# A change to a kernel

A Trainium2 kernel in Tile for eight cores. Each change is traced through the code before it is run; then its result is given, and at the end why.

## The inputs

From the reference program:

~~~python
D_MODEL = 1024
BATCH = 1
SEQ = 512
DEPTH = 1
MIX_WIDTH = D_MODEL
ATT_WIDTH = MIX_WIDTH // 2
RWKV_WIDTH = MIX_WIDTH - ATT_WIDTH
HEAD_DIM = 64
ATT_HEADS = ATT_WIDTH // HEAD_DIM
RWKV_HEAD_SIZE = 64
RWKV_HEADS = RWKV_WIDTH // RWKV_HEAD_SIZE
DILATED_PATTERNS = ((128, 1), (512, 4), (2048, 16))
ATT_BLOCK = 128
D_FF = ((8 * D_MODEL // 3 + 127) // 128) * 128
DECAY_LORA = max(32, int(round(1.8 * RWKV_WIDTH ** 0.5 / 32)) * 32)
ICL_LORA = max(32, int(round(1.8 * RWKV_WIDTH ** 0.5 / 32)) * 32)
GATE_LORA = max(32, int(round(0.6 * RWKV_WIDTH ** 0.8 / 32)) * 32)
IN_SPLITS = (ATT_WIDTH, ATT_WIDTH, ATT_WIDTH, RWKV_WIDTH, RWKV_WIDTH, RWKV_WIDTH, RWKV_WIDTH)
IN_COLS = sum(IN_SPLITS)
FFN_RESIDUAL = 0.5
RMS_EPS = 1e-6
GN_EPS = 64e-5
NEG_INF = -1e30
kernel_name = 'hymba_dilated_rwkv7_macaron'
~~~

The reference program's inputs, by name, type and shape, before any split over the cores:

~~~text
x: bfloat16 [1, 512, 1024]
ffn1_norm: bfloat16 [1, 1024]
ffn1_w_gate: bfloat16 [1, 1024, 2816]
ffn1_w_up: bfloat16 [1, 1024, 2816]
ffn1_w_down: bfloat16 [1, 2816, 1024]
mix_norm: bfloat16 [1, 1024]
w_in: bfloat16 [1, 1024, 3584]
q_norm: bfloat16 [1, 64]
k_norm: bfloat16 [1, 64]
mu_r: bfloat16 [1, 512]
mu_k: bfloat16 [1, 512]
mu_v: bfloat16 [1, 512]
mu_w: bfloat16 [1, 512]
mu_a: bfloat16 [1, 512]
mu_g: bfloat16 [1, 512]
w0: bfloat16 [1, 512]
w1: bfloat16 [1, 512, 32]
w2: bfloat16 [1, 32, 512]
a0: bfloat16 [1, 512]
a1: bfloat16 [1, 512, 32]
a2: bfloat16 [1, 32, 512]
g1: bfloat16 [1, 512, 96]
g2: bfloat16 [1, 96, 512]
k_k: bfloat16 [1, 512]
k_a: bfloat16 [1, 512]
r_k: bfloat16 [1, 8, 64]
ln_x_w: bfloat16 [1, 512]
ln_x_b: bfloat16 [1, 512]
w_out: bfloat16 [1, 1024, 1024]
ffn2_norm: bfloat16 [1, 1024]
ffn2_w_gate: bfloat16 [1, 1024, 2816]
ffn2_w_up: bfloat16 [1, 1024, 2816]
ffn2_w_down: bfloat16 [1, 2816, 1024]
~~~

## The kernel

This version passes the check below.

~~~python
import math
from concourse import bass, mybir
from concourse.masks import make_identity
BF = mybir.dt.bfloat16
F32 = mybir.dt.float32
FR = mybir.dt.float32r
I32 = mybir.dt.int32
ACT = mybir.ActivationFunctionType
OP = mybir.AluOpType
AX = mybir.AxisListType
ALL = ("core_a", "core_b", "hbm")
G = [list(range(8))]
FFT = [(0, 128), (128, 128), (256, 96)]
BIG = ("xhi", "xlo", "hh", "hl", "ha", "xf")
KEEP = ("x1", "MB", "xoT", "ob", "wcr", "dl", "nhalf")
C_DECAY = math.exp(-0.5)
def input_shard_spec():
    s = {}
    for n in ("ffn1_w_gate", "ffn1_w_up", "ffn2_w_gate", "ffn2_w_up"):
        s[n] = (None, None, ALL)
    for n in ("ffn1_w_down", "ffn2_w_down"):
        s[n] = (None, ALL, None)
    for n in ("mu_r", "mu_k", "mu_v", "w0", "a0", "k_k", "k_a", "ln_x_w", "ln_x_b"):
        s[n] = (None, ALL)
    for n in ("w2", "a2", "g2"):
        s[n] = (None, None, ALL)
    s["r_k"] = (None, ALL, None)
    return s
def kernel(tc, ins, outs):
    nc = tc.nc
    pe, ve, se, po, sy = nc.tensor, nc.vector, nc.scalar, nc.gpsimd, nc.sync
    pid = nc.partition_id()
    with tc.sbuf_pool(name="sb", bufs=1) as sb, tc.psum_pool(name="ps", bufs=8) as psp:
        _emit(tc, nc, pe, ve, se, po, sy, pid, sb, psp, ins, outs)
def _emit(tc, nc, pe, ve, se, po, sy, pid, sb, psp, ins, outs):
    cnt = [0]
    def T(shape, dt, name):
        n = 2 if dt == BF else 4
        for d in shape[1:]:
            n *= d
        if name in BIG:
            return sb.tile(list(shape), dt, name=name, tag="w8", bufs=4)
        if name[:2] in ("wg", "wu", "wd"):
            return sb.tile(list(shape), dt, name=name, tag=name[:2], bufs=1)
        if n == 4096:
            return sb.tile(list(shape), dt, name=name, tag="w4", bufs=8)
        if 1024 <= n <= 2080 and name not in KEEP:
            return sb.tile(list(shape), dt, name=name, tag="w2", bufs=33)
        return sb.tile(list(shape), dt, name=name)
    def PS(dt=F32, shape=None):
        cnt[0] += 1
        return psp.tile(shape or [128, 512 if dt != BF else 1024], dt, name="ps%d" % cnt[0], tag="b")
    def f32v(ap):
        return ap.bitcast(F32)
    xt = [T([128, 1024], BF, "xt%d" % i) for i in range(4)]
    prow = T([128, 128], BF, "prow")
    ve.memset(prow[:], 0.0)
    for i in range(4):
        (sy if i % 2 == 0 else se).dma_start(out=xt[i][:], in_=ins["x"][0, i * 128:(i + 1) * 128, :])
    sy.dma_start(out=prow[0:8, :], in_=ins["ffn1_norm"][0].rearrange("(c p) -> c p", p=128))
    wg1 = T([128, 8, 352], BF, "wg1")
    wu1 = T([128, 8, 352], BF, "wu1")
    for h in range(2):
        rs = slice(h * 512, h * 512 + 512)
        sy.dma_start(out=wg1[:, 4 * h:4 * h + 4, :], in_=ins["ffn1_w_gate"][0, rs].rearrange("(c p) f -> p c f", p=128))
        se.dma_start(out=wu1[:, 4 * h:4 * h + 4, :], in_=ins["ffn1_w_up"][0, rs].rearrange("(c p) f -> p c f", p=128))
    sy.dma_start(out=prow[8:16, :], in_=ins["mix_norm"][0].rearrange("(c p) -> c p", p=128))
    sy.dma_start(out=prow[16:24, :], in_=ins["ffn2_norm"][0].rearrange("(c p) -> c p", p=128))
    for j, n in enumerate(("mu_w", "mu_a", "mu_g")):
        sy.dma_start(out=prow[24 + 4 * j:28 + 4 * j, :], in_=ins[n][0].rearrange("(c p) -> c p", p=128))
    sy.dma_start(out=prow[36:37, 0:64], in_=ins["q_norm"][:, :])
    sy.dma_start(out=prow[36:37, 64:128], in_=ins["k_norm"][:, :])
    hv = {}
    for j, n in enumerate(("mu_r", "mu_k", "mu_v", "w0", "a0", "k_k", "k_a", "ln_x_w", "ln_x_b", "r_k")):
        src = ins[n][0] if n == "r_k" else ins[n][:, :]
        sy.dma_start(out=prow[37 + j:38 + j, 0:64], in_=src)
        hv[n] = 37 + j
    sy.dma_start(out=prow[47:48, 64:128], in_=ins["mu_v"][:, :])
    wcr = T([128, 512], BF, "wcr")
    po.dma_start(out=wcr[:], in_=ins["w_in"][0, bass.ds(pid * 128, 128), 3072:3584])
    l1b = T([128, 4, 160], BF, "l1b")
    sy.dma_start(out=l1b[:, :, 0:32], in_=ins["w1"][0].rearrange("(c p) f -> p c f", p=128))
    sy.dma_start(out=l1b[:, :, 32:128], in_=ins["g1"][0].rearrange("(c p) f -> p c f", p=128))
    sy.dma_start(out=l1b[:, :, 128:160], in_=ins["a1"][0].rearrange("(c p) f -> p c f", p=128))
    wd1 = T([128, 3, 1024], BF, "wd1")
    for k, (o, n) in enumerate(FFT):
        sy.dma_start(out=wd1[0:n, k, :], in_=ins["ffn1_w_down"][0, o:o + n, :])
    xo = T([64, 1024], BF, "xo")
    po.dma_start(out=xo[:], in_=ins["x"][0, bass.ds(pid * 64, 64), :])
    wh = T([128, 8, 384], BF, "wh")
    for j, col in enumerate((0, 512, 1024, 2560, 1536, 2048)):
        po.dma_start(out=wh[:, :, j * 64:(j + 1) * 64],
                     in_=ins["w_in"][0, :, bass.ds(pid * 64 + col, 64)].rearrange("(c p) f -> p c f", p=128))
    w2b = T([32, 64], BF, "w2b")
    g2b = T([96, 64], BF, "g2b")
    a2b = T([128, 64], BF, "a2b")
    sy.dma_start(out=w2b[:], in_=ins["w2"][0])
    sy.dma_start(out=g2b[:], in_=ins["g2"][0])
    sy.dma_start(out=a2b[96:128, :], in_=ins["a2"][0])
    wo = T([128, 8, 1024], BF, "wo")
    sy.dma_start(out=wo[0:64], in_=ins["w_out"][0, 0:512].rearrange("(r p) d -> p r d", p=64))
    sy.dma_start(out=wo[64:128], in_=ins["w_out"][0, 512:1024].rearrange("(r p) d -> p r d", p=64))
    wg2 = T([128, 8, 352], BF, "wg2")
    wu2 = T([128, 8, 352], BF, "wu2")
    wd2 = T([128, 3, 1024], BF, "wd2")
    sy.dma_start(out=wg2[:], in_=ins["ffn2_w_gate"][0].rearrange("(c p) f -> p c f", p=128))
    sy.dma_start(out=wu2[:], in_=ins["ffn2_w_up"][0].rearrange("(c p) f -> p c f", p=128))
    for k, (o, n) in enumerate(FFT):
        sy.dma_start(out=wd2[0:n, k, :], in_=ins["ffn2_w_down"][0, o:o + n, :])
    idb = T([128, 128], BF, "idb")
    make_identity(nc, idb[:])
    idf = T([128, 128], F32, "idf")
    make_identity(nc, idf[:])
    nhalf = T([128, 512], F32, "nhalf")
    po.memset(nhalf[:], -0.5)
    onesf = T([128, 128], F32, "onesf")
    ve.memset(onesf[:], 1.0)
    bd = T([128, 128], FR, "bd")
    ve.memset(f32v(bd[:]), 0.0)
    ve.memset(f32v(bd[0:64, 0:64]), 1.0)
    ve.memset(f32v(bd[64:128, 64:128]), 1.0)
    par = T([128, 128], F32, "par")
    gn1 = T([128, 8], F32, "gn1")
    p0 = PS(BF)
    pe.transpose(p0[:, 0:128], prow[:], idb[:])
    ve.tensor_copy(par[:], p0[:, 0:128])
    mixg = par[:, 8:16]
    f2g = par[:, 16:24]
    def col(n, a=0, b=64):
        return par[a:b, hv[n]:hv[n] + 1]
    prow1 = T([8, 128], BF, "prow1")
    se.dma_start(out=prow1[:], in_=ins["ffn1_norm"][0].rearrange("(c p) -> c p", p=128))
    p1 = PS(BF)
    pe.transpose(p1[:, 0:8], prow1[:], idb[0:8, 0:8])
    ve.tensor_copy(gn1[:], p1[:, 0:8])
    xhi = T([128, 8, 512], BF, "xhi")
    xlo = T([128, 8, 512], BF, "xlo")
    for c in range(8):
        pt = PS(BF)
        for i in range(4):
            pe.transpose(pt[:, i * 128:(i + 1) * 128], xt[i][:, c * 128:(c + 1) * 128], idb[:])
        se.activation(xhi[:, c, :], pt[:, 0:512], ACT.Copy, scale=gn1[:, c:c + 1])
        ve.scalar_tensor_tensor(xlo[:, c, :], pt[:, 0:512], gn1[:, c:c + 1], xhi[:, c, :], OP.mult, OP.subtract)
    ss = T([128, 4], F32, "ss")
    sqj = T([128, 1024], F32, "sqj")
    for i in range(4):
        se.activation(sqj[:], xt[i][:], ACT.Square, accum_out=ss[:, i:i + 1])
    rst = T([128, 4], F32, "rst")
    ve.tensor_scalar(rst[:], ss[:], 1.0 / 1024, 1e-6, OP.mult, OP.add)
    po.tensor_tensor(rst[:], rst[:], nhalf[:, 0:4], OP.pow)
    dg = T([128, 4, 128], F32, "dg")
    prb = PS()
    for i in range(4):
        ve.tensor_scalar(dg[:, i, :], idf[:], rst[:, i:i + 1], None, OP.mult)
        pe.matmul(prb[:, i * 128:(i + 1) * 128], onesf[:], dg[:, i, :], start=True, stop=True)
    rb = T([128, 512], F32, "rb")
    se.copy(rb[:], prb[:])
    ahi = [T([128, 512], BF, "ahi%d" % k) for k in range(3)]
    alo = [T([128, 512], BF, "alo%d" % k) for k in range(3)]
    for k, (o, n) in enumerate(FFT):
        pg, pu = PS(), PS()
        for c in range(8):
            pe.matmul(pg[0:n, :], wg1[:, c, o:o + n], xhi[:, c, :], start=c == 0, stop=False)
            pe.matmul(pg[0:n, :], wg1[:, c, o:o + n], xlo[:, c, :], start=False, stop=c == 7)
        for c in range(8):
            pe.matmul(pu[0:n, :], wu1[:, c, o:o + n], xhi[:, c, :], start=c == 0, stop=False)
            pe.matmul(pu[0:n, :], wu1[:, c, o:o + n], xlo[:, c, :], start=False, stop=c == 7)
        gs = T([128, 512], F32, "gs%d" % k)
        th = T([128, 512], F32, "th%d" % k)
        us = T([128, 512], F32, "us%d" % k)
        ve.tensor_tensor(gs[0:n], pg[0:n, :], rb[0:n], OP.mult)
        se.activation(th[0:n], gs[0:n], ACT.Tanh, scale=0.5)
        ve.tensor_tensor(us[0:n], pu[0:n, :], rb[0:n], OP.mult)
        ve.scalar_tensor_tensor(gs[0:n], th[0:n], 1.0, gs[0:n], OP.add, OP.mult)
        ve.tensor_tensor(us[0:n], gs[0:n], us[0:n], OP.mult)
        se.copy(ahi[k][0:n], us[0:n])
        ve.tensor_tensor(alo[k][0:n], us[0:n], ahi[k][0:n], OP.subtract)
    xoT = T([128, 8, 64], F32, "xoT")
    pxo = PS(BF)
    for c in range(8):
        pe.transpose(pxo[:, c * 64:(c + 1) * 64], xo[:, c * 128:(c + 1) * 128], idb[0:64, 0:64])
    ve.tensor_copy(xoT[:].rearrange("p c t -> p (c t)"), pxo[:, 0:512])
    omu = T([128, 12], F32, "omu")
    ve.tensor_scalar(omu[:], par[:, 24:36], -1.0, 1.0, OP.mult, OP.add)
    wct = T([128, 4, 128], F32, "wct")
    pw = PS(BF)
    for c in range(4):
        pe.transpose(pw[:, c * 128:(c + 1) * 128], wcr[:, c * 128:(c + 1) * 128], idb[:])
    se.copy(wct[:].rearrange("p c d -> p (c d)"), pw[:, 0:512])
    cr = T([128, 4, 320], F32, "cr")
    for c in range(4):
        for (lo, hi, mu, da, db) in ((0, 32, 0, 0, 32), (32, 128, 8, 64, 192), (128, 160, 4, 160, 288)):
            w = hi - lo
            po.tensor_scalar(cr[:, c, da:da + w], l1b[:, c, lo:hi], omu[:, mu + c:mu + c + 1], None, OP.mult)
            po.tensor_scalar(cr[:, c, db:db + w], l1b[:, c, lo:hi], par[:, 24 + mu + c:25 + mu + c], None, OP.mult)
    pc = PS()
    for c in range(4):
        pe.matmul(pc[:, 0:320], wct[:, c, :], cr[:, c, :], start=c == 0, stop=c == 3)
    cmy = T([128, 384], BF, "cmy")
    call = T([128, 8, 384], BF, "call")
    se.copy(cmy[:, 0:64], pc[:, 0:64])
    ve.tensor_tensor(cmy[:, 64:128], pc[:, 0:64], cmy[:, 0:64], OP.subtract)
    se.copy(cmy[:, 128:384], pc[:, 64:320])
    with tc.collective(replica_groups=G, shared_outs=[call[:]], sems=1) as cc:
        (s0,) = cc.sems
        inc = cc.remote_dma_broadcast_einops(call[:], cmy[:], remote_sem=s0, repeat="R p f -> S p R f")
        cc.wait_inc(s0, inc, acquire=[call[:]])
    ys = [T([128, 8, 2, 64], F32, "ys%d" % i) for i in range(4)]
    yr = [T([128, 8, 2, 64], F32, "yr%d" % i) for i in range(4)]
    x1 = T([128, 8, 64], F32, "x1")
    with tc.collective(replica_groups=G, shared_outs=[t[:] for t in yr], sems=4) as cc:
        for i in range(4):
            for mm in range(2):
                m = 2 * i + mm
                pd = PS()
                for k, (o, n) in enumerate(FFT):
                    pe.matmul(pd[:], wd1[0:n, k, m * 128:(m + 1) * 128], ahi[k][0:n], start=k == 0, stop=False)
                    pe.matmul(pd[:], wd1[0:n, k, m * 128:(m + 1) * 128], alo[k][0:n], start=False, stop=k == 2)
                if mm == 0:
                    se.copy(ys[i][:, :, mm, :], pd[:].rearrange("p (s t) -> p s t", t=64))
                else:
                    ve.tensor_copy(ys[i][:, :, mm, :], pd[:].rearrange("p (s t) -> p s t", t=64))
            inc = cc.remote_dma_broadcast_einops(yr[i][:].rearrange("p r m t -> p r (m t)"),
                                                 ys[i][:].rearrange("p r m t -> p r (m t)"),
                                                 remote_sem=cc.sems[i], rearrange="R p S c -> S p R c")
        for i in range(4):
            cc.wait_inc(cc.sems[i], inc, acquire=[yr[i][:]])
    for i in range(4):
        xs = T([128, 128], F32, "xs%d" % i)
        ve.tensor_reduce(xs[:], yr[i][:].rearrange("p r m t -> p (m t) r"), AX.X, OP.add)
        ve.scalar_tensor_tensor(x1[:, 2 * i:2 * i + 2, :].rearrange("p c t -> p (c t)"), xs[:], 0.25,
                                xoT[:, 2 * i:2 * i + 2, :].rearrange("p c t -> p (c t)"), OP.mult, OP.add)
    def norm(src, gain, name):
        sq = T([128, 8, 64], F32, name + "sq")
        se.activation(sq[:], src[:], ACT.Square)
        s1 = T([128, 64], F32, name + "s1")
        ve.tensor_reduce(s1[:], sq[:].rearrange("p c t -> p t c"), AX.X, OP.add)
        pn = PS()
        pe.matmul(pn[:, 0:64], onesf[:], s1[:], start=True, stop=True)
        rr_ = T([128, 64], F32, name + "rr")
        ve.tensor_scalar(rr_[:], pn[:, 0:64], 1.0 / 1024, 1e-6, OP.mult, OP.add)
        po.tensor_tensor(rr_[:], rr_[:], nhalf[:, 0:64], OP.pow)
        xg = T([128, 8, 64], F32, name + "xg")
        po.tensor_tensor(xg[:], src[:], gain.unsqueeze(2).to_broadcast([128, 8, 64]), OP.mult)
        h = T([128, 8, 64], F32, name + "h")
        ve.tensor_tensor(h[:], xg[:], rr_[:].unsqueeze(1).to_broadcast([128, 8, 64]), OP.mult)
        return h
    h2 = norm(x1, mixg, "n2")
    h2h = T([128, 512], BF, "h2h")
    h2l = T([128, 512], BF, "h2l")
    se.copy(h2h[:], h2[:].rearrange("p c t -> p (c t)"))
    ve.tensor_tensor(h2l[:], h2[:].rearrange("p c t -> p (c t)"), h2h[:], OP.subtract)
    hh = T([128, 8, 8, 64], BF, "hh")
    hl = T([128, 8, 8, 64], BF, "hl")
    with tc.collective(replica_groups=G, shared_outs=[hh[:], hl[:]], sems=2) as cc:
        inc = cc.remote_dma_broadcast_einops(hh[:].rearrange("p r c t -> p r (c t)"), h2h[:], remote_sem=cc.sems[0], repeat="R p f -> S p R f")
        inc = cc.remote_dma_broadcast_einops(hl[:].rearrange("p r c t -> p r (c t)"), h2l[:], remote_sem=cc.sems[1], repeat="R p f -> S p R f")
        cc.wait_inc(cc.sems[0], inc, acquire=[hh[:]])
        cc.wait_inc(cc.sems[1], inc, acquire=[hl[:]])
    def proj(wfun, lo=False, lowfun=None):
        p = PS()
        for c in range(8):
            pe.matmul(p[:], wfun(c), hh[:, :, c, :], start=c == 0, stop=(c == 7 and not lo))
        if lo:
            for c in range(8):
                pe.matmul(p[:], wfun(c), hl[:, :, c, :], start=False, stop=c == 7)
        return p
    p_w = proj(lambda c: call[:, c, 0:128], lo=True)
    p_bs = proj(lambda c: call[:, c, 256:384])
    p_as = proj(lambda c: call[:, c, 128:256])
    p_rk = proj(lambda c: wh[:, c, 256:384])
    p_v = proj(lambda c: wh[:, c, 128:256])
    p_qk = proj(lambda c: wh[:, c, 0:128])
    wsb = T([128, 513], F32, "wsb")
    ve.memset(wsb[:, 0:1], 0.0)
    se.copy(wsb[:, 1:513], p_w[:])
    z1 = T([32, 512], F32, "z1")
    z2 = T([32, 512], F32, "z2")
    ve.tensor_tensor(z1[:], p_w[0:32, :], wsb[32:64, 0:512], OP.add)
    ve.tensor_tensor(z2[:], p_w[64:96, :], wsb[96:128, 0:512], OP.add)
    ve.tensor_tensor(z1[:], z1[:], z2[:], OP.add)
    tw = T([32, 512], BF, "tw")
    se.activation(tw[:], z1[:], ACT.Tanh)
    bsb = T([128, 513], F32, "bsb")
    ve.memset(bsb[:, 0:1], 0.0)
    se.copy(bsb[:, 1:513], p_bs[:])
    zga = T([128, 512], FR, "zga")
    ve.tensor_tensor(zga[:], p_as[:], bsb[:, 0:512], OP.add)
    pz = PS()
    pe.matmul(pz[0:64, :], w2b[:], tw[:], start=True, stop=True)
    a2r = T([128, 64], FR, "a2r")
    ve.tensor_copy(a2r[96:128], a2b[96:128])
    pa = PS()
    pe.matmul(pa[0:64, :], a2r[96:128], zga[96:128], start=True, stop=True)
    sgt = T([96, 512], F32, "sgt")
    sg = T([96, 512], BF, "sg")
    se.activation(sgt[:], f32v(zga[0:96]), ACT.Tanh, scale=0.5)
    po.tensor_scalar(sg[:], sgt[:], 0.5, 0.5, OP.mult, OP.add)
    pgt = PS()
    pe.matmul(pgt[0:64, :], g2b[:], sg[:], start=True, stop=True)
    hw0 = T([64, 2], F32, "hw0")
    ve.tensor_scalar(hw0[:, 0:2], par[0:64, hv["w0"]:hv["w0"] + 2], 0.5, None, OP.mult)
    ld = T([64, 512], F32, "ld")
    se.activation(ld[:], pz[0:64, :], ACT.Tanh, scale=0.5, bias=hw0[:, 0:1])
    ve.tensor_scalar(ld[:], ld[:], -0.5 * C_DECAY, -0.5 * C_DECAY, OP.mult, OP.add)
    av = T([64, 512], F32, "av")
    se.activation(av[:], pa[0:64, :], ACT.Tanh, scale=0.5, bias=hw0[:, 1:2])
    ve.tensor_scalar(av[:], av[:], 0.5, 0.5, OP.mult, OP.add)
    gT = T([64, 512], F32, "gT")
    se.copy(gT[:], pgt[0:64, :])
    msk0 = T([64, 8, 64], F32, "msk0")
    po.memset(msk0[:], 1.0)
    po.memset(msk0[:, :, 0:1], 0.0)
    L = T([64, 512], F32, "L")
    ve.tensor_tensor_scan(L[:], msk0[:].rearrange("p c t -> p (c t)"), ld[:], 0.0, OP.mult, OP.add)
    eL = T([64, 8, 65], F32, "eL")
    enL = T([64, 512], F32, "enL")
    po.memset(eL[:, :, 0:1], 1.0)
    se.activation(eL[:, :, 1:65], L[:].rearrange("p (c t) -> p c t", t=64), ACT.Exp)
    se.activation(enL[:], L[:], ACT.Exp, scale=-1.0)
    om = T([128, 3], F32, "om")
    ve.tensor_scalar(om[:, :], par[:, 37:40], -1.0, 1.0, OP.mult, OP.add)
    omv = T([128, 1], F32, "omv")
    ve.tensor_scalar(omv[:], par[:, 47:48], -1.0, 1.0, OP.mult, OP.add)
    def shifted(p, a, mu, omu_, name, musrc):
        cur = T([64, 513], F32, name + "c")
        po.memset(cur[:, 0:1], 0.0)
        se.copy(cur[:, 1:513], p[a:a + 64, :])
        df = T([64, 512], F32, name + "d")
        ve.tensor_tensor(df[:], cur[:, 0:512], cur[:, 1:513], OP.subtract)
        o = T([64, 512], F32, name)
        ve.scalar_tensor_tensor(o[:], df[:], mu, cur[:, 1:513], OP.mult, OP.add)
        return o
    kT = shifted(p_rk, 64, col("mu_k"), None, "kT", None)
    rT = shifted(p_rk, 0, col("mu_r"), None, "rT", None)
    vT = shifted(p_v, 64, col("mu_v"), None, "vT", None)
    kk = T([64, 512], F32, "kk")
    ve.tensor_scalar(kk[:], kT[:], col("k_k"), None, OP.mult)
    kks = T([64, 512], FR, "kks")
    se.activation(kks[:], kk[:], ACT.Square)
    pk = PS()
    pe.matmul(pk[0:64, :], bd[0:64, 0:64], kks[:], start=True, stop=True)
    nk = T([64, 512], F32, "nk")
    ve.tensor_scalar(nk[:], pk[0:64, :], 1e-24, None, OP.max)
    po.tensor_tensor(nk[:], nk[:], nhalf[0:64], OP.pow)
    ve.tensor_tensor(kk[:], kk[:], nk[:], OP.mult)
    oka = T([64, 1], F32, "oka")
    ve.tensor_scalar(oka[:], col("k_a"), -1.0, 1.0, OP.mult, OP.add)
    k2 = T([64, 512], F32, "k2")
    ve.tensor_scalar(k2[:], av[:], col("k_a"), oka[:], OP.mult, OP.add)
    ve.tensor_tensor(k2[:], k2[:], kT[:], OP.mult)
    bv = T([64, 512], F32, "bv")
    po.tensor_tensor(bv[:], kk[:], av[:], OP.mult)
    eLp = eL[:, :, 0:64]
    eLc = eL[:, :, 1:65]
    def c3(ap):
        return ap.rearrange("p (c t) -> p c t", t=64)
    At = T([64, 512], FR, "At")
    Bt = T([64, 512], FR, "Bt")
    Kt = T([64, 512], FR, "Kt")
    Rt = T([64, 512], FR, "Rt")
    ve.scalar_tensor_tensor(c3(At[:]), c3(kk[:]), -1.0, eLp, OP.mult, OP.mult)
    ve.tensor_tensor(Bt[:], bv[:], enL[:], OP.mult)
    ve.tensor_tensor(Kt[:], k2[:], enL[:], OP.mult)
    ve.tensor_tensor(c3(Rt[:]), c3(rT[:]), eLc, OP.mult)
    Bh = T([64, 512], F32, "Bh")
    Kh = T([64, 512], F32, "Kh")
    eLend = eL[:, :, 64:65].to_broadcast([64, 8, 64])
    po.tensor_tensor(c3(Bh[:]), c3(f32v(Bt[:])), eLend, OP.mult)
    po.tensor_tensor(c3(Kh[:]), c3(f32v(Kt[:])), eLend, OP.mult)
    mU = T([128, 128], F32, "mU")
    mUi = T([128, 128], F32, "mUi")
    mL = T([128, 128], F32, "mL")
    for m_, pat, cm, base, in ((mU, [[1, 128]], -1, -1), (mUi, [[1, 128]], -1, 0), (mL, [[-1, 128]], 1, -1)):
        po.memset(m_[:], 0.0)
        po.memset(m_[0:64, 0:64], 1.0)
        po.memset(m_[64:128, 64:128], 1.0)
        po.affine_select(m_[:], m_[:], pat, OP.is_ge, 0.0, base, cm)
    Am = T([128, 4, 64], FR, "Am")
    Bm = T([128, 4, 64], FR, "Bm")
    Km = T([128, 4, 64], FR, "Km")
    Vm = T([128, 4, 64], FR, "Vm")
    for n_, (src, dst) in enumerate(((f32v(At[:]), Am), (Bh[:], Bm), (Kh[:], Km), (vT[:], Vm))):
        pt = PS()
        for i in range(4):
            pe.transpose(pt[:, i * 64:(i + 1) * 64], src[:, i * 128:(i + 1) * 128], idf[0:64, 0:64])
        (se.copy if n_ % 2 else ve.tensor_copy)(dst[:].rearrange("p a b -> p (a b)"), pt[:, 0:256])
    def score(l, r, mask, name):
        p = PS()
        for i in range(4):
            s = slice(i * 128, (i + 1) * 128)
            pe.matmul(p[:, s], l[:, s], r[:, s], start=True, stop=True)
        t = T([128, 4, 128], FR, name)
        ve.tensor_tensor(t[:], p[:].rearrange("p (a b) -> p a b", b=128), mask[:].unsqueeze(1).to_broadcast([128, 4, 128]), OP.mult)
        return t
    U = score(Bt, At, mU, "U0")
    Tm = score(At, Bt, mL, "T0")
    AK = score(Kt, At, mU, "AK")
    RB = score(Bt, Rt, mUi, "RB")
    RK = score(Kt, Rt, mUi, "RK")
    Z = T([128, 4, 128], FR, "Z0")
    px = PS()
    for i in range(4):
        pe.matmul(px[:, i * 64:(i + 1) * 64], AK[:, i, :], Vm[:, i, :], start=True, stop=True)
    se.copy(Z[:, :, 64:128], px[:, 0:256].rearrange("p (a b) -> p a b", b=64))
    ve.tensor_copy(Z[:, :, 0:64], f32v(Am[:]))
    for it in range(6):
        last = it == 5
        pz_ = PS()
        for i in range(4):
            pe.matmul(pz_[:, i * 128:(i + 1) * 128], U[:, i, :], Z[:, i, :], start=True, stop=True)
        if not last:
            pu_, pt_ = PS(), PS()
            for i in range(4):
                pe.matmul(pu_[:, i * 128:(i + 1) * 128], Tm[:, i, :], U[:, i, :], start=True, stop=True)
            for i in range(4):
                pe.matmul(pt_[:, i * 128:(i + 1) * 128], U[:, i, :], Tm[:, i, :], start=True, stop=True)
            U2 = T([128, 4, 128], FR, "U%d" % (it + 1))
            se.copy(U2[:].rearrange("p a b -> p (a b)"), pu_[:])
            if it < 4:
                T2 = T([128, 4, 128], FR, "T%d" % (it + 1))
                se.copy(T2[:].rearrange("p a b -> p (a b)"), pt_[:])
        Z2 = T([128, 4, 128], FR, "Z%d" % (it + 1))
        ve.tensor_tensor(Z2[:].rearrange("p a b -> p (a b)"), pz_[:], f32v(Z[:]).rearrange("p a b -> p (a b)"), OP.add)
        Z = Z2
        if not last:
            U = U2
            if it < 4:
                Tm = T2
    pG, pN = [PS(), PS()], [PS(), PS()]
    for c in range(8):
        i, h = c // 2, c % 2
        cs = slice(i * 64, (i + 1) * 64)
        hs = slice(h * 64, h * 64 + 64)
        pe.matmul(pG[h][0:64, cs], Z[hs, i, 0:64], Bm[hs, i, :], start=True, stop=True)
        pe.matmul(pN[h][0:64, cs], Bm[hs, i, :], Z[hs, i, 64:128], start=True, stop=False)
        pe.matmul(pN[h][0:64, cs], Km[hs, i, :], Vm[hs, i, :], start=False, stop=True)
    Dg = T([64, 8, 64], F32, "Dg")
    po.tensor_tensor(Dg[:], idf[0:64, 0:64].unsqueeze(1).to_broadcast([64, 8, 64]), eLend, OP.mult)
    Gs = T([64, 8, 64], FR, "Gs")
    Ns = T([64, 8, 64], F32, "Ns")
    for h in range(2):
        hv_ = "p (i h) t -> p i h t"
        ve.tensor_tensor(Gs[:].rearrange(hv_, h=2)[:, :, h, :], pG[h][0:64, 0:256].rearrange("p (c t) -> p c t", t=64),
                         Dg[:].rearrange(hv_, h=2)[:, :, h, :], OP.add)
        se.copy(Ns[:].rearrange(hv_, h=2)[:, :, h, :], pN[h][0:64, 0:256].rearrange("p (c t) -> p c t", t=64))
    pR = PS()
    for i in range(4):
        pe.matmul(pR[0:64, i * 128:(i + 1) * 128], Z[:, i, 0:64], RB[:, i, :], start=True, stop=True)
    Rb = T([64, 512], FR, "Rb")
    ve.tensor_tensor(Rb[:], pR[0:64, :], f32v(Rt[:]), OP.add)
    pY = PS()
    for i in range(4):
        s = slice(i * 128, (i + 1) * 128)
        pe.matmul(pY[0:64, s], Z[:, i, 64:128], RB[:, i, :], start=i == 0, stop=False, skip_group_check=True)
        pe.matmul(pY[0:64, s], Vm[:, i, :], RK[:, i, :], start=False, stop=False, skip_group_check=True)
    S = T([64, 64], FR, "S1")
    ve.tensor_copy(S[:], Ns[:, 0, :])
    for c in range(1, 8):
        cs = slice(c * 64, (c + 1) * 64)
        if c < 7:
            pS = PS()
            pe.matmul(pS[0:64, 0:64], Gs[:, c, :], S[:], start=True, stop=True)
            S2 = T([64, 64], FR, "S%d" % (c + 1))
            ve.tensor_tensor(S2[:], pS[0:64, 0:64], Ns[:, c, :], OP.add)
        pe.matmul(pY[0:64, cs], S[:], Rb[:, cs], start=False, stop=c == 7, skip_group_check=True)
        S = S2
    ob = T([128, 512], BF, "ob")
    y = T([64, 512], FR, "y")
    se.copy(y[:], pY[0:64, :])
    pm = PS()
    pe.matmul(pm[0:64, :], bd[0:64, 0:64], y[:], start=True, stop=True)
    yc = T([64, 512], F32, "yc")
    ve.scalar_tensor_tensor(yc[:], pm[0:64, :], -1.0 / 64, f32v(y[:]), OP.mult, OP.add)
    ysq = T([64, 512], FR, "ysq")
    se.activation(ysq[:], yc[:], ACT.Square)
    pv = PS()
    pe.matmul(pv[0:64, :], bd[0:64, 0:64], ysq[:], start=True, stop=True)
    rv_ = T([64, 512], F32, "rv_")
    ve.tensor_scalar(rv_[:], pv[0:64, :], 1.0 / 64, 64e-5, OP.mult, OP.add)
    po.tensor_tensor(rv_[:], rv_[:], nhalf[0:64], OP.pow)
    ve.tensor_tensor(yc[:], yc[:], rv_[:], OP.mult)
    bn = T([64, 512], FR, "bn")
    ve.scalar_tensor_tensor(bn[:], rT[:], col("r_k"), k2[:], OP.mult, OP.mult)
    pb = PS()
    pe.matmul(pb[0:64, :], bd[0:64, 0:64], bn[:], start=True, stop=True)
    bo = T([64, 512], F32, "bo")
    ve.tensor_tensor(bo[:], pb[0:64, :], vT[:], OP.mult)
    ve.tensor_scalar(bo[:], bo[:], col("ln_x_b"), None, OP.add)
    ve.scalar_tensor_tensor(yc[:], yc[:], col("ln_x_w"), bo[:], OP.mult, OP.add)
    ve.tensor_tensor(ob[64:128, :], yc[:], gT[:], OP.mult)
    dl = T([128, 512], I32, "dl")
    po.iota(dl[:], [[-1, 512]], 384, 1)
    df_ = T([128, 512], F32, "df_")
    ve.tensor_copy(df_[:], dl[:])
    c_a = T([128, 512], F32, "c_a")
    c_b = T([128, 512], F32, "c_b")
    MB = T([128, 512], F32, "MB")
    di = T([128, 512], I32, "di")
    ve.tensor_scalar(di[:], dl[:], 3, None, OP.bitwise_and)
    ve.tensor_scalar(c_a[:], di[:], 0.0, None, OP.is_equal)
    ve.tensor_scalar(di[:], dl[:], 15, None, OP.bitwise_and)
    ve.tensor_scalar(c_b[:], di[:], 0.0, None, OP.is_equal)
    ve.tensor_tensor(c_a[:], c_a[:], c_b[:], OP.add)
    ve.scalar_tensor_tensor(c_a[:], df_[:], 128.0, c_a[:], OP.is_le, OP.add)
    ve.scalar_tensor_tensor(c_a[:], df_[:], 0.0, c_a[:], OP.is_ge, OP.mult)
    ve.tensor_scalar(MB[:], c_a[:], 0.0, -1e30, OP.is_equal, OP.mult)
    ve.tensor_scalar(c_b[:], c_a[:], 2.0, math.log(2.0), OP.is_equal, OP.mult)
    ve.tensor_tensor(MB[:], MB[:], c_b[:], OP.add)
    ve.tensor_scalar(c_b[:], c_a[:], 3.0, math.log(3.0), OP.is_equal, OP.mult)
    ve.tensor_tensor(MB[:], MB[:], c_b[:], OP.add)
    qsq = T([128, 512], FR, "qsq")
    se.activation(qsq[:], p_qk[:], ACT.Square)
    pq = PS()
    pe.matmul(pq[:], bd[:], qsq[:], start=True, stop=True)
    rq = T([128, 512], F32, "rq")
    ve.tensor_scalar(rq[:], pq[:], 1.0 / 64, 1e-6, OP.mult, OP.add)
    po.tensor_tensor(rq[:], rq[:], nhalf[:], OP.pow)
    qn = T([64, 512], FR, "qn")
    kn = T([64, 512], FR, "kn")
    qg = T([64, 1], F32, "qg")
    ve.tensor_scalar(qg[:], par[0:64, 36:37], 0.125, None, OP.mult)
    ve.scalar_tensor_tensor(qn[:], p_qk[0:64, :], qg[:], rq[0:64], OP.mult, OP.mult)
    ve.scalar_tensor_tensor(kn[:], p_qk[64:128, :], par[64:128, 36:37], rq[64:128], OP.mult, OP.mult)
    avT = T([64, 512], BF, "avT")
    se.copy(avT[:], p_v[0:64, :])
    aV = T([128, 4, 64], BF, "aV")
    pt = PS(BF)
    for i in range(4):
        pe.transpose(pt[:, i * 64:(i + 1) * 64], avT[:, i * 128:(i + 1) * 128], idb[0:64, 0:64])
    se.copy(aV[:].rearrange("p a b -> p (a b)"), pt[:, 0:256])
    nmx = T([128, 4], F32, "nmx")
    den = T([128, 4], F32, "den")
    pO = PS()
    for b in range(4):
        n = (b + 1) * 128
        p = PS()
        pe.matmul(p[:, 0:n], qn[:, b * 128:(b + 1) * 128], kn[:, 0:n], start=True, stop=True)
        sm = T([128, 512], F32, "sm%d" % b)
        ve.tensor_tensor(sm[:, 0:n], p[:, 0:n], MB[:, 384 - 128 * b:512], OP.add)
        ve.tensor_reduce(nmx[:, b:b + 1], sm[:, 0:n], AX.X, OP.max, negate=True)
        pe_ = T([128, 512], BF, "pe%d" % b)
        se.activation(pe_[:, 0:n], sm[:, 0:n], ACT.Exp, bias=nmx[:, b:b + 1], accum_out=den[:, b:b + 1])
        rd = T([128, 1], F32, "rd%d" % b)
        ve.reciprocal(rd[:], den[:, b:b + 1])
        ve.tensor_scalar(pe_[:, 0:n], pe_[:, 0:n], rd[:], None, OP.mult)
        ptp = PS(BF)
        for j in range(b + 1):
            pe.transpose(ptp[:, j * 128:(j + 1) * 128], pe_[:, j * 128:(j + 1) * 128], idb[:])
        pT = T([128, 4, 128], BF, "pT%d" % b)
        se.copy(pT[:, 0:b + 1, :].rearrange("p a b -> p (a b)"), ptp[:, 0:n])
        for j in range(b + 1):
            pe.matmul(pO[0:64, b * 128:(b + 1) * 128], aV[:, j, :], pT[:, j, :], start=j == 0, stop=j == b)
    ve.tensor_copy(ob[0:64, :], pO[0:64, :])
    orv = T([128, 8, 64], BF, "orv")
    with tc.collective(replica_groups=G, shared_outs=[orv[:]], sems=1) as cc:
        inc = cc.remote_dma_broadcast_einops(orv[:], ob[:].rearrange("p (s t) -> p s t", t=64), remote_sem=cc.sems[0], rearrange="R p S t -> S p R t")
        cc.wait_inc(cc.sems[0], inc, acquire=[orv[:]])
    px2 = PS()
    for m in range(8):
        for r in range(8):
            pe.matmul(px2[:, m * 64:(m + 1) * 64], wo[:, r, m * 128:(m + 1) * 128], orv[:, r, :], start=r == 0, stop=r == 7)
    x2 = T([128, 8, 64], F32, "x2")
    ve.tensor_tensor(x2[:].rearrange("p c t -> p (c t)"), px2[:], x1[:].rearrange("p c t -> p (c t)"), OP.add)
    h3 = norm(x2, f2g, "n3")
    h3b = T([128, 512], BF, "h3b")
    se.copy(h3b[:], h3[:].rearrange("p c t -> p (c t)"))
    ha = T([128, 8, 8, 64], BF, "ha")
    with tc.collective(replica_groups=G, shared_outs=[ha[:]], sems=1) as cc:
        inc = cc.remote_dma_broadcast_einops(ha[:].rearrange("p r c t -> p r (c t)"), h3b[:], remote_sem=cc.sems[0], repeat="R p f -> S p R f")
        cc.wait_inc(cc.sems[0], inc, acquire=[ha[:]])
    x2b = T([128, 8, 64], BF, "x2b")
    po.tensor_copy(x2b[:], x2[:])
    pxt = PS(BF)
    for c in range(8):
        a = 64 * (c // 4)
        pe.transpose(pxt[a:a + 64, (c % 4) * 128:(c % 4 + 1) * 128], x2b[:, c, :], idb[:])
    x2t = T([128, 512], F32, "x2t")
    se.copy(x2t[:], pxt[:, 0:512])
    act = [T([128, 4, 8, 16], BF, "act%d" % k) for k in range(3)]
    for k, (o, n) in enumerate(FFT):
        pg, pu = PS(), PS()
        for c in range(8):
            pe.matmul(pg[0:n, :], wg2[:, c, o:o + n], ha[:, :, c, :], start=c == 0, stop=c == 7)
        for c in range(8):
            pe.matmul(pu[0:n, :], wu2[:, c, o:o + n], ha[:, :, c, :], start=c == 0, stop=c == 7)
        th = T([128, 512], F32, "th2%d" % k)
        se.activation(th[0:n], pg[0:n, :], ACT.Tanh, scale=0.5)
        ve.scalar_tensor_tensor(th[0:n], th[0:n], 1.0, pg[0:n, :], OP.add, OP.mult)
        sj = "p (s q j) -> p s q j"
        ve.tensor_tensor(act[k][0:n].rearrange("p q s j -> p s q j"), th[0:n].rearrange(sj, s=8, q=4), pu[0:n, :].rearrange(sj, s=8, q=4), OP.mult)
    sel = T([128, 4, 64], BF, "sel")
    for jt in range(4):
        po.memset(sel[:, jt, :], 0.0)
    self_ = T([128, 16], F32, "self_")
    ve.tensor_reduce(self_[:], idb[:].rearrange("p (r j) -> p j r", j=16), AX.X, OP.add)
    for jt in range(4):
        po.tensor_copy(sel[:, jt, jt * 16:(jt + 1) * 16], self_[:])
    y2 = [T([128, 1024], BF, "y2%d" % j) for j in range(4)]
    y2r = [T([128, 1024], BF, "y2r%d" % j) for j in range(4)]
    pf = PS()
    with tc.collective(replica_groups=G, shared_outs=[t[:] for t in y2r], sems=4) as cc:
        for jt in range(4):
            for h in range(2):
                pd = PS()
                for k, (o, n) in enumerate(FFT):
                    pe.matmul(pd[:], act[k][0:n, jt].rearrange("p s j -> p (s j)"), wd2[0:n, k, h * 512:(h + 1) * 512], start=k == 0, stop=k == 2)
                if h == 0:
                    se.copy(y2[jt][:, 0:512], pd[:])
                else:
                    ve.tensor_copy(y2[jt][:, 512:1024], pd[:])
            inc = cc.remote_dma_broadcast_einops(y2r[jt][:], y2[jt][:], remote_sem=cc.sems[jt], rearrange="R (S j) f -> S (R j) f")
        for jt in range(4):
            cc.wait_inc(cc.sems[jt], inc, acquire=[y2r[jt][:]])
    for jt in range(4):
        for h in range(2):
            pe.matmul(pf[h * 64:(h + 1) * 64, :], sel[:, jt, :], y2r[jt][:, h * 512:(h + 1) * 512], start=jt == 0, stop=jt == 3, skip_group_check=True)
    x3 = T([128, 512], BF, "x3")
    ve.scalar_tensor_tensor(x3[:], pf[:], 0.25, x2t[:], OP.mult, OP.add)
    xf = T([128, 8, 512], BF, "xf")
    with tc.collective(replica_groups=G, shared_outs=[xf[:]], sems=1) as cc:
        inc = cc.remote_dma_broadcast_einops(xf[:], x3[:], remote_sem=cc.sems[0], repeat="R p f -> S p R f")
        cc.wait_inc(cc.sems[0], inc, acquire=[xf[:]])
    ov = outs[0][0].rearrange("(r t) d -> t r d", t=64)
    sy.dma_start(out=ov[:, :, 0:512], in_=xf[0:64])
    se.dma_start(out=ov[:, :, 512:1024], in_=xf[64:128])
~~~

## The check

Each version is built for the chip and then run in the instruction-level simulator with its race detector on. The run must end, and the outputs must be finite and agree with the reference within bounds. A version can fail by a data race, a semaphore race, a deadlock, NaN or inf, wrong values, a read of memory that it has not written, or a refusal by the build. The simulator fills memory that was never written with NaN and refuses most reads of bytes that still belong to an earlier tile. Tile gives a tile its slot at its first write; tiles of one tag take their slots in the order in which the code first writes them, while other ready work may be reordered; a deadlock over slots is found when the kernel is built. The race detector takes semaphore waits and drains, with what follows from them, as order. Queue order serves between TensorE's matmuls and transposes, except in the row-tile case below; on another engine it does not order a compute instruction's write after an earlier compute instruction's read, whatever the distance. It also counts as data races, when nothing orders them, two engines on one PSUM bank and 32-partition quadrant, reads included; two matmuls from different row tiles of one tiling mode into one bank and quadrant; and two Pool instructions in which different Q7 cores both read or both write the same 16 partitions, the cores being counted from each operand's start partition. A wait on an engine's compute instruction covers its earlier compute instructions. Most reads of SBUF or PSUM bytes last written under another tensor's name are refused, padding included.

## Change 1, to the kernel above

~~~diff
--- before.py
+++ after.py
@@ -52,6 +52,18 @@
         return psp.tile(shape or [128, 512 if dt != BF else 1024], dt, name="ps%d" % cnt[0], tag="b")
     def f32v(ap):
         return ap.bitcast(F32)
+    def rsqrt(ap, src, scale, eps):
+        se.activation(ap, src, ACT.Ln, scale=scale, bias=cst[0:ap.shape[0], eps:eps + 1])
+        se.activation(ap, ap, ACT.Exp, scale=-0.5)
+    def sigm(ap, src, scale=-1.0, bias=0.0):
+        se.activation(ap, src, ACT.Exp, scale=scale, bias=bias)
+        ve.tensor_scalar(ap, ap, 1e30, 1.0, OP.min, OP.add)
+        ve.reciprocal(ap, ap)
+    cst = T([128, 4], F32, "cst")
+    ve.memset(cst[:, 0:1], 1e-6)
+    ve.memset(cst[:, 1:2], 64e-5)
+    ve.memset(cst[:, 2:3], 0.0)
+    junk = T([128, 1], F32, "junk")
     xt = [T([128, 1024], BF, "xt%d" % i) for i in range(4)]
     prow = T([128, 128], BF, "prow")
     ve.memset(prow[:], 0.0)
@@ -111,8 +123,6 @@
     make_identity(nc, idb[:])
     idf = T([128, 128], F32, "idf")
     make_identity(nc, idf[:])
-    nhalf = T([128, 512], F32, "nhalf")
-    po.memset(nhalf[:], -0.5)
     onesf = T([128, 128], F32, "onesf")
     ve.memset(onesf[:], 1.0)
     bd = T([128, 128], FR, "bd")
@@ -146,8 +156,7 @@
     for i in range(4):
         se.activation(sqj[:], xt[i][:], ACT.Square, accum_out=ss[:, i:i + 1])
     rst = T([128, 4], F32, "rst")
-    ve.tensor_scalar(rst[:], ss[:], 1.0 / 1024, 1e-6, OP.mult, OP.add)
-    po.tensor_tensor(rst[:], rst[:], nhalf[:, 0:4], OP.pow)
+    rsqrt(rst[:], ss[:], 1.0 / 1024, 0)
     dg = T([128, 4, 128], F32, "dg")
     prb = PS()
     for i in range(4):
@@ -175,6 +184,7 @@
         ve.tensor_tensor(us[0:n], gs[0:n], us[0:n], OP.mult)
         se.copy(ahi[k][0:n], us[0:n])
         ve.tensor_tensor(alo[k][0:n], us[0:n], ahi[k][0:n], OP.subtract)
+    se.activation(junk[:], cst[:, 0:1], ACT.Ln)
     xoT = T([128, 8, 64], F32, "xoT")
     pxo = PS(BF)
     for c in range(8):
@@ -238,8 +248,7 @@
         pn = PS()
         pe.matmul(pn[:, 0:64], onesf[:], s1[:], start=True, stop=True)
         rr_ = T([128, 64], F32, name + "rr")
-        ve.tensor_scalar(rr_[:], pn[:, 0:64], 1.0 / 1024, 1e-6, OP.mult, OP.add)
-        po.tensor_tensor(rr_[:], rr_[:], nhalf[:, 0:64], OP.pow)
+        rsqrt(rr_[:], pn[:, 0:64], 1.0 / 1024, 0)
         xg = T([128, 8, 64], F32, name + "xg")
         po.tensor_tensor(xg[:], src[:], gain.unsqueeze(2).to_broadcast([128, 8, 64]), OP.mult)
         h = T([128, 8, 64], F32, name + "h")
@@ -280,7 +289,8 @@
     ve.tensor_tensor(z2[:], p_w[64:96, :], wsb[96:128, 0:512], OP.add)
     ve.tensor_tensor(z1[:], z1[:], z2[:], OP.add)
     tw = T([32, 512], BF, "tw")
-    se.activation(tw[:], z1[:], ACT.Tanh)
+    sigm(z1[:], z1[:], 2.0)
+    ve.tensor_scalar(tw[:], z1[:], -2.0, 1.0, OP.mult, OP.add)
     bsb = T([128, 513], F32, "bsb")
     ve.memset(bsb[:, 0:1], 0.0)
     se.copy(bsb[:, 1:513], p_bs[:])
@@ -294,18 +304,18 @@
     pe.matmul(pa[0:64, :], a2r[96:128], zga[96:128], start=True, stop=True)
     sgt = T([96, 512], F32, "sgt")
     sg = T([96, 512], BF, "sg")
-    se.activation(sgt[:], f32v(zga[0:96]), ACT.Tanh, scale=0.5)
-    po.tensor_scalar(sg[:], sgt[:], 0.5, 0.5, OP.mult, OP.add)
+    se.activation(sgt[:], f32v(zga[0:96]), ACT.Exp, scale=-1.0)
+    ve.tensor_scalar(sgt[:], sgt[:], 1e30, 1.0, OP.min, OP.add)
+    with nc.allow_low_precision(reason="bf16 matmul operand"):
+        ve.reciprocal(sg[:], sgt[:])
     pgt = PS()
     pe.matmul(pgt[0:64, :], g2b[:], sg[:], start=True, stop=True)
     hw0 = T([64, 2], F32, "hw0")
-    ve.tensor_scalar(hw0[:, 0:2], par[0:64, hv["w0"]:hv["w0"] + 2], 0.5, None, OP.mult)
+    ve.tensor_scalar(hw0[:, 0:2], par[0:64, hv["w0"]:hv["w0"] + 2], -1.0, None, OP.mult)
     ld = T([64, 512], F32, "ld")
-    se.activation(ld[:], pz[0:64, :], ACT.Tanh, scale=0.5, bias=hw0[:, 0:1])
-    ve.tensor_scalar(ld[:], ld[:], -0.5 * C_DECAY, -0.5 * C_DECAY, OP.mult, OP.add)
+    sigm(ld[:], pz[0:64, :], -1.0, hw0[:, 0:1])
     av = T([64, 512], F32, "av")
-    se.activation(av[:], pa[0:64, :], ACT.Tanh, scale=0.5, bias=hw0[:, 1:2])
-    ve.tensor_scalar(av[:], av[:], 0.5, 0.5, OP.mult, OP.add)
+    sigm(av[:], pa[0:64, :], -1.0, hw0[:, 1:2])
     gT = T([64, 512], F32, "gT")
     se.copy(gT[:], pgt[0:64, :])
     msk0 = T([64, 8, 64], F32, "msk0")
@@ -316,8 +326,8 @@
     eL = T([64, 8, 65], F32, "eL")
     enL = T([64, 512], F32, "enL")
     po.memset(eL[:, :, 0:1], 1.0)
-    se.activation(eL[:, :, 1:65], L[:].rearrange("p (c t) -> p c t", t=64), ACT.Exp)
-    se.activation(enL[:], L[:], ACT.Exp, scale=-1.0)
+    se.activation(eL[:, :, 1:65], L[:].rearrange("p (c t) -> p c t", t=64), ACT.Exp, scale=-C_DECAY)
+    se.activation(enL[:], L[:], ACT.Exp, scale=C_DECAY)
     om = T([128, 3], F32, "om")
     ve.tensor_scalar(om[:, :], par[:, 37:40], -1.0, 1.0, OP.mult, OP.add)
     omv = T([128, 1], F32, "omv")
@@ -342,7 +352,7 @@
     pe.matmul(pk[0:64, :], bd[0:64, 0:64], kks[:], start=True, stop=True)
     nk = T([64, 512], F32, "nk")
     ve.tensor_scalar(nk[:], pk[0:64, :], 1e-24, None, OP.max)
-    po.tensor_tensor(nk[:], nk[:], nhalf[0:64], OP.pow)
+    rsqrt(nk[:], nk[:], 1.0, 2)
     ve.tensor_tensor(kk[:], kk[:], nk[:], OP.mult)
     oka = T([64, 1], F32, "oka")
     ve.tensor_scalar(oka[:], col("k_a"), -1.0, 1.0, OP.mult, OP.add)
@@ -477,8 +487,7 @@
     pv = PS()
     pe.matmul(pv[0:64, :], bd[0:64, 0:64], ysq[:], start=True, stop=True)
     rv_ = T([64, 512], F32, "rv_")
-    ve.tensor_scalar(rv_[:], pv[0:64, :], 1.0 / 64, 64e-5, OP.mult, OP.add)
-    po.tensor_tensor(rv_[:], rv_[:], nhalf[0:64], OP.pow)
+    rsqrt(rv_[:], pv[0:64, :], 1.0 / 64, 1)
     ve.tensor_tensor(yc[:], yc[:], rv_[:], OP.mult)
     bn = T([64, 512], FR, "bn")
     ve.scalar_tensor_tensor(bn[:], rT[:], col("r_k"), k2[:], OP.mult, OP.mult)
@@ -514,8 +523,7 @@
     pq = PS()
     pe.matmul(pq[:], bd[:], qsq[:], start=True, stop=True)
     rq = T([128, 512], F32, "rq")
-    ve.tensor_scalar(rq[:], pq[:], 1.0 / 64, 1e-6, OP.mult, OP.add)
-    po.tensor_tensor(rq[:], rq[:], nhalf[:], OP.pow)
+    rsqrt(rq[:], pq[:], 1.0 / 64, 0)
     qn = T([64, 512], FR, "qn")
     kn = T([64, 512], FR, "kn")
     qg = T([64, 1], F32, "qg")
~~~

### Trace

1. The diff, hunk by hunk.
 - New helpers `rsqrt` (two ScalarE ops) and `sigm` (ScalarE Exp, VectorE min/add, VectorE reciprocal); new tiles `cst` [128,4] F32 with columns 0 to 2 memset, and `junk` [128,1].
 - `nhalf` and its Pool memset go.
 - `rst` goes through `rsqrt`, column 0.
 - A dummy `ACT.Ln` into `junk` after the FFN1 loop.
 - `rr_` in `norm` through `rsqrt`, reading PSUM `pn[:, 0:64]` on ScalarE.
 - `tw` from `sigm(z1, z1, 2.0)` and an affine.
 - `sg` by Exp, min/add, reciprocal into bf16; `hw0` scaled by -1; `ld` and `av` by `sigm`.
 - `eL`, `enL` take scales -C_DECAY and C_DECAY.
 - `nk`, `rv_`, `rq` through `rsqrt`, columns 2, 1, 0.
 No semaphores, collectives or matmuls are touched.

2. Is any use of `nhalf` left? The old readers were `rst` (0:4), `rr_` (0:64), `nk` (0:64 partitions), `rv_` and `rq`. All five lines are removed by the diff. The string in `KEEP` is only a name. Closed.

3. Who writes `cst` before each read? The bias is `cst[0:ap.shape[0], eps:eps + 1]`, with eps 0, 1 or 2. `ve.memset(cst[:, 0:1], 1e-6)`, `[:, 1:2]` with 64e-5 and `[:, 2:3]` with 0.0 cover 128 partitions each. Column 3 stays NaN, but no call gives eps = 3, and the dummy reads column 0. Row counts: rst 128, rr_ 128, nk 64, rv_ 64, rq 128, matching the source rows. `rsqrt` names `cst` as a closure variable; its first call, at `rst`, comes long after the assignment. Closed by those memsets.

4. Are the `rsqrt` values right? Exp(-0.5·Ln(scale·s + eps)) is (scale·s + eps)^-0.5. For rst: 1/1024 and 1e-6, as before; rr_: the same; rv_: 1/64 and 64e-5; rq: 1/64 and 1e-6. For nk: `ve.tensor_scalar(nk[:], pk[0:64, :], 1e-24, None, OP.max)` remains, so Ln sees at least 1e-24, about -55.3, and Exp gives at most 1e12, finite. The Trainium skill on ScalarE gives func(scale·in + bias) with a per-partition bias pointer, so the form is legal. Sums of squares plus a positive eps keep Ln away from zero and negatives elsewhere.

5. Is the in-place pair in `rsqrt` ordered? The second op reads and writes `ap` right after the first writes it on the same ScalarE queue. That queue alone would not make the read safe. All these tiles are tracked pool tiles outside any critical section, so the RAW is recorded and a wait is generated. The same tracking covers `sigm`, where ScalarE writes, VectorE rewrites, and `ve.reciprocal(ap, ap)` reads again. No custom semaphore steps around it.

6. Does the dummy harm? `se.activation(junk[:], cst[:, 0:1], ACT.Ln)` computes ln(1e-6) = -13.8 and nothing reads it. `junk` has its own tag (4 bytes, below 1024), so it takes no w2 slot. Closed.

7. tanh through `sigm`: z1 becomes 1/(1 + min(e^{2z},1e30)); `tw` = 1 - 2·that. At z = 0: 1 - 2·0.5 = 0. At large z: 1. At very negative z: 1 - 2 = -1. This equals tanh. Cancellation near zero costs roughly an fp32 rounding at 1, or up to some 1e-5 with the chip's Exp fit; `tw` then goes to bf16 and into a decay LoRA, so the absolute error stays small. z1 keeps [32,512] F32 and has no later reader.

8. The sigmoids. `hw0` is -w0 and -a0 (rows 40 and 41, adjacent in `hv`). `sigm(ld[:], pz[0:64, :], -1.0, hw0[:, 0:1])` gives exp(-(pz + w0)), then 1/(1+·), the sigmoid. The old ld was -0.5C·tanh(·/2) - 0.5C = -C·sigmoid; the new ld lacks the factor -C. Is that made good everywhere? The only reader of `ld` is the scan into `L`, linear with mask multipliers, so L_old = -C·L_new. The readers of `L` are eL and enL: exp(-C·L_new) = exp(L_old), exp(C·L_new) = exp(-L_old). Both compensated. At t = 63 in a chunk, L_new ≤ 64 and C = 0.6065, so enL ≤ e^38.8, the same range as before. `av` was 0.5 + 0.5 tanh, the same sigmoid, also equal.

9. `sg`: Exp of -zga over 96 partitions, min 1e30, add 1, reciprocal to bf16: sigmoid, as before. The clamp turns an Exp overflow into 1e30, and 1e-30 results. Output bf16 in SBUF, input fp32 in SBUF: legal for VectorE, with the low-precision context wrapped round the line. Whether the builder demands that context does not matter once it is there; its spelling cannot be checked from the printed lines.

10. Slots. `nhalf` was in `KEEP`, hence outside w2; `cst` is 16 bytes and `junk` 4, also outside. No w2, w4 or w8 tile is added or removed, and first writes keep their sequence: z1, z2, tw; zga, sgt, sg, ld, av; nk; rv_; rq. Each tile has the same consumers, so 33 slots face the same live set. SBUF shrinks by about 2 KiB. No new cyclic slot wait appears.

11. PSUM. `pn`, `pv` and `pq` are now read by ScalarE instead of VectorE; `pz` and `pa` were already read by ScalarE. Each has one reader after its matmul. Could that reader meet another engine in the same bank? Each PS tile takes a whole bank, and same-bank accesses by two engines are serialised by dependency tracking. The Trainium skill on PSUM lets ScalarE read fp32 there. Closed.

12. Pool. Only removals happen: five pow ops, the memset and the `sg` affine. The Pool ops left in `norm` (`xg`) use `src` and `gain`, neither touched. New VectorE ops have one tensor input, so no two-quadrant pair is created.

13. Weighing: every operand has a writer, the algebra matches, slots are unchanged. The riskiest new access is `cst[0:ap.shape[0], eps:eps + 1]`, closed by the three memsets; the riskiest arithmetic is the dropped -C factor, closed by both Exp scales. What remains is the builder's treatment of the bf16 reciprocal, which is guarded. The forecast is a pass.

Verdict before the run: it passes the check (chance of passing: 88 in 100).

### Result

The version produced NaN or inf.

~~~text
concourse.bass_interp.WorkerFailure: Worker process crashed during simulation: 1 (exit code 1), 2 (exit code 1), 3 (exit code 1), 4 (exit code 1), 5 (exit code 1), 6 (exit code 1), 7 (exit code 1), 8 (exit code 1)
Worker 1 raised bass_rust.NonfiniteError: dt.float32@z1_672_set:[[512, 32], [1, 512]]_acted has 8176 nonfinite elements, 49.90234375%
(The other workers' errors are in this exception's `raised`, and on stderr.)
~~~

## Trying a fix

Worker 1 reports 8176 nonfinite values, 49.90234375% of the 32 by 512 elements, in `z1`, marked `_acted`. The likely writer is the in-place Exp that `sigm(z1[:], z1[:], 2.0)` emits, which replaced a bounded Tanh. An fp32 exponential overflows above about 88.7, so every z above about 44.4 becomes inf. Nearly half the elements fit large pre-activations of both signs. `OP.min` with 1e30 runs only after the inf is written and refused. A repair that keeps Exp has to bound the argument before Exp. Inside `sigm` one line also covers `ld` and `av`; `sgt` repeats the slip outside the helper, on `zga`, and needs its own bound. Limits of ±40 keep 2z at or below 80 and leave tanh and sigmoid saturated.

~~~diff
--- before.py
+++ after.py
@@ -57,5 +57,6 @@
         se.activation(ap, ap, ACT.Exp, scale=-0.5)
     def sigm(ap, src, scale=-1.0, bias=0.0):
-        se.activation(ap, src, ACT.Exp, scale=scale, bias=bias)
+        ve.tensor_scalar(ap, src, -40.0, 40.0, OP.max, OP.min)
+        se.activation(ap, ap, ACT.Exp, scale=scale, bias=bias)
         ve.tensor_scalar(ap, ap, 1e30, 1.0, OP.min, OP.add)
         ve.reciprocal(ap, ap)
@@ -305,5 +306,6 @@
     sgt = T([96, 512], F32, "sgt")
     sg = T([96, 512], BF, "sg")
-    se.activation(sgt[:], f32v(zga[0:96]), ACT.Exp, scale=-1.0)
+    ve.tensor_scalar(sgt[:], f32v(zga[0:96]), -40.0, 40.0, OP.max, OP.min)
+    se.activation(sgt[:], sgt[:], ACT.Exp, scale=-1.0)
     ve.tensor_scalar(sgt[:], sgt[:], 1e30, 1.0, OP.min, OP.add)
     with nc.allow_low_precision(reason="bf16 matmul operand"):
~~~

The largest argument is 80 for `z1`, 40 for `sgt`, and 40 plus a bias for `ld` and `av`, so Exp stays finite unless a bias passes about 48. The error from the bound is near e^-40 for moderate biases. No tile is added and the first writes keep their sequence; Tile orders the new VectorE writes before Exp. The remaining risk is a later value fault that the stop at `z1` hid, such as one in an Ln-based `rsqrt`. Chance of passing: 84 in 100.

The patched version passed the check.

The run confirms that with the arguments bounded ahead of Exp the whole check passes, so the check finds no fault outside the four bounded Exps; whether `sgt`, `ld` or `av` would also have overflowed behind `z1` is not shown. The patched version was not run on a chip. The patch cures the overflow and keeps the change, at the price of one more VectorE instruction ahead of each of the four Exps. The bounds for `sgt`, `ld` and `av` were not tested alone, and `hw0` is added after its bound, so a very large bias stays unguarded.

## Why change 1 failed

The deciding rule comes from the check's text and the message: an inf in an activation's own result fails, whatever a later instruction makes of it. Before the change the bounded `ACT.Tanh` protected `tw`, `sgt`, `ld` and `av`.

By the code's arithmetic the inf becomes 1e30, its reciprocal about 1e-30 and `tw` 1, the right tanh; chip not run. If a chip follows that arithmetic, only the checker objects.

The trace in hindsight. Step 7 is where the forecast went wrong: "At large z: 1" follows the formula to its end and never asks what e^(2z) holds between the Exp and the clamp. Step 9 came closer with "The clamp turns an Exp overflow into 1e30": it admits the overflow for `sgt` and closes on the final value, although the check fails on inf in the Exp's own result. Step 8 bounds enL by e^38.8 but gives no bound to the Exp inside `sigm`.

The printed code shows the danger. `OP.min` with 1e30 has work to do only if the Exp can exceed 1e30, and no printed line of the failing version clamps `z1`, a sum of projections, ahead of scale 2.0. The inputs' size is not printed, so the share of nonfinite elements could not be foretold, but the missing guard could; the patched version supplies it. Step 13 ranked `cst` and the -C factor as riskiest and left the Exp out. Steps 3, 4 and 10, on `cst`, `rsqrt` and the slots, hold.

To carry over. When a bounded activation such as Tanh is replaced by Exp plus a clamp and reciprocal, bound the Exp's own output for the largest input: under a check that refuses inf on the way, a clamp in the following instruction comes too late.
